# A change to a kernel

A Trainium2 kernel in raw Bass. Each change is traced through the code before it is run; then its result is given, and at the end why.

## The inputs

From the reference program:

~~~python
D_MODEL = 1024
BATCH = 1
SEQ = 256
DEPTH = 2
CHUNK = 64
N_MIXERS = 2
MIX_WIDTH = D_MODEL // 2
SGU_CHUNK = 128
SGU_HEADS = 4
SGU_HEAD_DIM = MIX_WIDTH // SGU_HEADS
CONV_WIDTH = 3
N_MEM = 256
XA_HEADS = 4
XA_HEAD_DIM = MIX_WIDTH // XA_HEADS
N_EXPERTS = 16
N_GROUPS = 4
GROUP_SIZE = N_EXPERTS // N_GROUPS
TOP_K = 2
D_EXPERT = D_MODEL // 2
N_A = (DEPTH + 1) // 2
N_B = DEPTH // 2
ALPHA = (2 * DEPTH) ** 0.25
BETA = (8 * DEPTH) ** -0.25
LN_EPS = 1e-5
H_A = 8
NOPE = 64
ROPE_D = 32
V_A = 64
Q_LORA = 256
KV_LORA = 128
W_A = H_A * V_A
H_B = 8
HD_B = 64
W_B = H_B * HD_B
H_C = 8
HD_C = 64
W_C = H_C * HD_C
DECAY_LORA = 64
AAA_LORA = 64
MV_LORA = 32
SHIFT_COLS = 3 * W_C + DECAY_LORA + AAA_LORA
ROPE_THETA = 10000.0
Q_BLOCK = 128
RWKV_DECAY_SCALE = 0.606531
GN_EPS = 64e-5
EPS = 1e-6
NEG_INF = -1e30
IN_SIZES = (Q_LORA, KV_LORA, ROPE_D, W_A,
            W_B, W_B, W_B, H_B, W_B,
            SHIFT_COLS, W_C,
            3 * D_MODEL)
IN_COLS = sum(IN_SIZES)
def setup_inputs(seed=0):
    out = dict(first_inputs(seed))
    for name, value in second_inputs(seed + 1).items():
        if name != "x":
            out[name + "_2"] = value
    return out
def setup_inputs(seed=0):
    import zlib
    import numpy as np
    out = dict(_drawn_inputs(seed))
    spreads = {}
    factors = {'sgu_ln_g': 3.352,
     'sgu_b': 2.82,
     'mla_qa_g_2': 8.0,
     'mla_kva_g_2': 8.0,
     'mla_q_g_2': 8.0,
     'mla_knope_g_2': 8.0,
     'mla_krope_g_2': 8.0,
     'fox_q_g_2': 8.0,
     'fox_k_g_2': 8.0,
     'rwkv_k_k_2': 4.502,
     'rwkv_lnx_g_2': 6.327,
     'rwkv_lnx_b_2': 6.379}
    for name, (base, spread) in spreads.items():
        noise = np.random.default_rng([zlib.crc32(name.encode()), seed]).standard_normal(out[name].shape)
        drawn = base * np.exp(spread * noise) if base else spread * noise
        out[name] = __import__('jax').numpy.asarray(drawn.astype(out[name].dtype))
    for name, factor in factors.items():
        out[name] = (out[name] * factor).astype(out[name].dtype)
    return out
~~~

## The kernel

This version passes the check below. Parts that the changes do not touch are left out, as marked.

~~~python
import concourse.bass as bass
from concourse import mybir
from contextlib import ExitStack
P = 128
T = 256
TT = T // P
D = 1024
KD = D // P
MIX = 512
KM = MIX // P
NHX = 4
XSCALE = P ** -0.5
NE, NG, GS = 16, 4, 4
F = 512
DEPTH = 2
# ... lines 16 to 18 left out
HC = 64
NOPE, ROPE, QK = 64, 32, 96
HALF = ROPE // 2
# ... lines 22 to 24 left out
DECAY = -0.606531
SLOT = 4096
# ... lines 27 to 33 stand in the diff
LOADS_FIRST = [[SLOT] * 9, [SLOT] * 6]
LOADS_SECOND = ([KD * LAT, SLOT, SLOT, 1536, 1024, SLOT, SLOT, SLOT, SLOT, SLOT, SLOT, KD * P] + [SLOT] * 4 +
                [SLOT // 2, SLOT] * 2 + [SLOT] * 5)
C_ID, C_STRICT, C_INCL, C_BLOCK, C_TRI, C_ONES, C_LEV = [P * n for n in range(7)]
# ... lines 38 to 51 left out
NROWA = R_RB + NE
ROWS = {}
NROWS = 0
for _name, _n in (("norm", D), ("qa", 256), ("kva", 128), ("q", QK), ("kn", NOPE), ("kr", ROPE), ("fq", HC),
                  ("fk", HC), ("bf", NH), ("lg", MIX), ("lb", MIX)):
# ... lines 57 to 62 stand in the diff
    AX = mybir.AxisListType.X
    MUL, ADD, SUB, MAX, MIN = ALU.mult, ALU.add, ALU.subtract, ALU.max, ALU.min
    ctx = ExitStack()
    with ctx:
# ... lines 67 to 69 left out
        def sem(name):
            if name not in semaphores:
                semaphores[name] = ctx.enter_context(nc.semaphore(name))
            return semaphores[name]
        def v3(ap, a):
# ... lines 75 to 84 stand in the diff
        rows = sb("rows", NROWS)
# ... lines 86 to 91 stand in the diff
            def __init__(self, at=0):
                self.at = at
            def __call__(self, *shape):
                n = 1
                for s in shape:
# ... lines 97 to 107 left out
        def mat(c):
            return cst[:, c:c + P]
        def mat4(c):
            return bc(mat(c).unsqueeze(1), P, 4, P)
        ident = mat(C_ID)
# ... lines 113 to 116 left out
        S_BN, S_MV, S_VAR, S_RSTD = small[:, 0:24], small[:, 24:28], small[:, 28:60], small[:, 60:92]
        S_MX, S_NM, S_SUM, S_RS = small[:, 92:108], small[:, 108:124], small[:, 124:140], small[:, 140:156]
        S_SC, S_SEL, S_COMB = small[:, 160:192], small[:, 192:224], small[:, 224:256]
        S_GSC, S_GRANK, S_RANK = small[:, 256:264], small[:, 264:272], small[:, 272:304]
        S_BIG, S_BIG2 = small[:, 304:432], small[:, 432:560]
# ... lines 122 to 127 stand in the diff
        rowa_sb = c1(NROWA)
        kT, vmem = c1(4, T), c1(TT, MIX)
        base1 = c1.at
        qT = c1(4, T)
        catT = c1(KD, T)
# ... lines 133 to 136 left out
        sgw = c1(4, P)
        xsc, xPT = c1(NHX, TT, T), c1(NHX, TT, T)
# ... lines 139 to 153 stand in the diff
        rlT, klT, vlT = sh[:, 0:4, :], sh[:, 4:8, :], sh[:, 8:12, :]
        lora_sb = c2(1152)
        wup, vdown, vup = lora_sb[:, 0:512], v3(lora_sb[:, 512:640], 4), lora_sb[:, 640:1152]
        wff_sb = c2(KD, NH)
# ... lines 158 to 188 left out
        def flat2(ap):
            return ap.rearrange("p a b -> p (a b)")
# ... lines 191 to 209 left out
        class Counts:
# ... lines 211 to 216 left out
            def sends(self, s):
                first = 1 if s in bank_free else 0
# ... lines 219 to 238 left out
        per_body = GS * PER_EXPERT
        @block.sync
        def _(sp):
            n = 0
            def load(src, width):
                nonlocal n
                if n >= RING:
                    sp.wait_ge(sem("ring_free"), n - RING + 1)
                s = n % RING
                sp.dma_start(ring[:, s * SLOT:s * SLOT + width], src).then_inc(sem(f"ring_full{s}"), 16)
                n += 1
            sp.dma_start(memT, memT0).then_inc(sem("memT_loaded"), 16)
            for i in range(DEPTH):
                at = 0
                for width in LOADS_FIRST[i]:
                    load((wfirst0, wfirst1)[i][:, at:at + width], width)
# ... lines 255 to 267 stand in the diff
                with sp.If(spilt > 0):
                    for s in range(per_body):
                        if s == 1:
# ... lines 271 to 277 stand in the diff
                    load(wsecond[l, :, at:at + width], width)
                    at += width
            sp.wait_ge(sem("x_ready"), 2 * DEPTH + DEPTH)
            sp.dma_start(out, x_nat).then_inc(sem("out_stored"), 16)
            sp.wait_ge(sem("out_stored"), 16)
        @block.gpsimd
        def _(pool):
# ... lines 285 to 287 left out
            pool.dma_start(sgw, sguT).then_inc(sem("par_loaded"), 16)
# ... lines 289 to 304 stand in the diff
                pool.dma_start(lora_sb, lora[l, :, :]).then_inc(sem("lora_loaded"), 16)
                pool.dma_start(wff_sb, wff[l, :, :, :]).then_inc(sem("lora_loaded"), 16)
        @block.tensor
        def _(pe_eng):
            pe = TensorCounts()
            def mark(ins, full):
                if full is not None:
                    ins.then_inc(bank_full[full], 1)
                elif pe.pending:
                    pe.pending -= 1
                    ins.then_inc(sem("ring_free"), 1)
            def mm(o, lhsT, rhs, start=True, stop=True, full=None, loose=False):
                mark(nc.tensor.matmul(o, lhsT, rhs, start=start, stop=stop, skip_group_check=loose), full)
            def tr(o, i, full=None):
                mark(nc.tensor.transpose(o, i, ident), full)
            def slot(width=SLOT):
# ... lines 321 to 325 left out
            def transpose_tokens(src, first, second):
                for g, b in enumerate((0, 5, 1, 6)):
                    tt, half = g // 2, g % 2
# ... lines 329 to 361 left out
            for i in range(DEPTH):
# ... lines 363 to 433 left out
                for tt in range(TT):
                    for k in range(KD):
                        mm(bank[:, tt * NE:(tt + 1) * NE], xT[:, k, tt * P:(tt + 1) * P], rwt[:, k, :],
                           start=k == 0, stop=k == KD - 1, full=5 if tt and k == KD - 1 else None)
                pe_eng.wait_ge(sem("group_ready"), pe.next("group_ready"))
# ... lines 439 to 445 stand in the diff
                pe_eng.wait_ge(sem("slots_ready"), pe.next("slots_ready"))
# ... lines 447 to 462 left out
                pe_eng.wait_ge(sem("spill_known"), i + 1)
# ... lines 464 to 480 stand in the diff
                    def up(e):
# ... lines 482 to 488 stand in the diff
                    def turn(e):
                        pe_eng.wait_ge(sem(kind + "h_ready"), one + (e + 1))
                        for k in range(KM):
                            ins = nc.tensor.transpose(banks[6][:, k * P:(k + 1) * P], hh[:, k * P:(k + 1) * P], ident)
                            if e < GS - 1 and k == 0:
                                ins.then_inc(sem(kind + "ring_free"), 1)
                        ins.then_inc(sem(kind + "hT_full"), 1)
# ... lines 496 to 509 stand in the diff
                        if n == 1:
                            ins.then_inc(sem(kind + "ring_free"), 1)
                        elif e == GS - 1:
                            ins.then_inc(sem(kind + "down_full"), 1)
                    gate(0)
                    up(0)
                    for e in range(1, GS):
                        gate(e)
                        turn(e - 1)
                        up(e)
                        down(e - 1, 0)
                        if e == GS - 1:
                            turn(e)
# ... lines 523 to 537 stand in the diff
                    for k in range(KD):
                        for tt in range(TT):
                            nc.tensor.matmul(banks[4 + k // 4][:, (k % 4) * P:(k % 4 + 1) * P], x_nat[:, tt, k * P:(k + 1) * P],
                                             pick[:, tt, 0, :], start=tt == 0, stop=tt == 1)
                    for tt in range(TT):
                        nc.tensor.matmul(banks[6][:, 0:GS], pick[:, tt, 0, :], S_C4[:, tt * GS:(tt + 1) * GS], start=tt == 0, stop=tt == 1)
                    for tt in range(TT):
                        ins = nc.tensor.transpose(banks[7][:, tt * P:(tt + 1) * P], pick[:, tt, 0, :], ident)
                    ins.then_inc(sem(kind + "gathered"), 1)
# ... lines 547 to 555 stand in the diff
                        mm(banks[b][:, :], put[:, b // 2, g, :], og[:, g, (b % 2) * 512:(b % 2 + 1) * 512], start=g == 0, stop=False, loose=True)
                with pe_eng.If(spilt > 0):
                    for b in range(4):
                        nc.tensor.matmul(banks[b][:, :], put_spill[:, b // 2, :], og_spill[:, (b % 2) * 512:(b % 2 + 1) * 512],
# ... lines 560 to 843 left out
        def _(act_eng):
# ... lines 845 to 857 left out
            for i in range(DEPTH):
# ... lines 859 to 862 left out
                for h in range(NHX):
                    act_eng.wait_ge(sem("max_ready"), act.next("max_ready"))
                    for tt in range(TT):
                        ins = nc.scalar.activation(xsc[:, h, tt, :], xsc[:, h, tt, :], ACT.Exp, bias=S_NM[:, h * TT + tt:h * TT + tt + 1],
# ... lines 867 to 879 left out
                else:
# ... lines 881 to 885 left out
                    nc.scalar.activation(S_MARK[:, 0:1], cgT[:, 3, 0:1], ACT.Copy).then_inc(sem("gelu_done"), act.sends(sem("gelu_done")))
# ... lines 887 to 894 left out
                act_eng.wait_ge(bank_full[5], act.next(("full", 5)))
                nc.scalar.activation(S_SC, banks[5][:, 0:TT * NE], ACT.Sigmoid).then_inc(bank_free[5], act.sends(bank_free[5]))
                act_eng.wait_ge(act.last, act.value)
                nc.scalar.activation(S_MARK[:, 1:2], S_SC[:, 0:1], ACT.Copy).then_inc(sem("scores_ready"), act.sends(sem("scores_ready")))
                for k, b in ((1, 5), (3, 6), (5, 7), (7, 5)):
                    copy_out(xg[:, :, k, :], b, v3(banks[b][:, :], NG))
                act_eng.wait_ge(act.last, act.value)
                nc.scalar.activation(S_MARK[:, 2:3], S_SC[:, 0:1], ACT.Silu).then_inc(sem("silu_done"), 1)
                for tt in range(TT):
# ... lines 904 to 939 stand in the diff
                    act_shift(5 + m, 2)
            def act_shift(b, tiles):
                if act.shifts:
                    act_eng.wait_ge(sem("shift_done"), act.next("shift_done"))
                act.shifts += 1
                act_eng.wait_ge(bank_full[b], act.next(("full", b)))
                nc.scalar.activation(pcol[:, 0:tiles, 1:T + 1], v3(banks[b][:, 0:tiles * T], tiles), ACT.Copy).then_inc(bank_free[b], act.sends(bank_free[b]))
                act_eng.wait_ge(act.last, act.value)
                nc.scalar.activation(S_MARK[:, 0:1], pcol[:, tiles - 1, T:T + 1], ACT.Copy).then_inc(sem("shift_in"), act.sends(sem("shift_in")))
# ... lines 949 to 955 left out
            def softmax():
                for half in range(2):
                    act_eng.wait_ge(sem("max_ready"), act.next("max_ready"))
                    for h in range(4):
                        for tt in range(TT):
                            at = half * 8 + tt * 4 + h
                            span = Pm[:, half * 4 + h, 0:P] if tt == 0 else Pm[:, half * 4 + h, P:3 * P]
                            ins = nc.scalar.activation(span, span, ACT.Exp, bias=S_NM[:, at:at + 1], accum_out=S_SUM[:, at:at + 1])
# ... lines 964 to 1043 left out
        def _(dve_eng):
# ... lines 1045 to 1078 left out
            for i in range(DEPTH):
# ... lines 1080 to 1140 left out
                        if n:
                            tile_stats(y_nat, tt)
# ... lines 1143 to 1148 stand in the diff
                dve_eng.wait_ge(dve.last, dve.value)
                pairs = v3(S_BIG[:, 0:48], TT * NG)
# ... lines 1151 to 1156 left out
                def ranks(vals, a, dst):
# ... lines 1158 to 1161 left out
                    v.tensor_tensor(v4(gt, a, GS), other, own, ALU.is_gt).then_inc(dve_step, dve.sends(dve_step))
                    v.tensor_tensor(v4(eq, a, GS), other, own, ALU.is_equal).then_inc(dve_step, dve.sends(dve_step))
                    dve_eng.wait_ge(dve.last, dve.value)
                    v.tensor_tensor(v3(eq, a), v3(eq, a), per_column(cst[:, C_TIE:C_TIE + GS * GS], a), MUL).then_inc(dve_step, dve.sends(dve_step))
# ... lines 1166 to 1190 left out
                v.tensor_tensor(v3(S_C4, TT), v3(S_C4, TT), per_channel(S_RS[:, 0:TT], GS), MUL).then_inc(sem("comb_ready"), dve.sends(sem("comb_ready")))
# ... lines 1192 to 1198 left out
                v.tensor_copy(spill_info[:, 1:2], S_CNT[:, 1:2]).then_inc(sem("spill_known"), dve.sends(sem("spill_known")))
                for k, b in ((0, 0), (2, 1), (4, 2), (6, 3)):
# ... lines 1201 to 1224 stand in the diff
                    dve_eng.wait_ge(sem(kind + "places"), 1)
# ... lines 1226 to 1234 stand in the diff
                    v.scalar_tensor_tensor(y_nat[:, b // 2, half], x_nat[:, b // 2, half], ALPHA, banks[b][:, :], MUL, ADD).then_inc(bank_free[b], dve.sends(bank_free[b]))
# ... lines 1236 to 1245 left out
            def mean_eps(at, n, width, eps, last):
                ins = v.tensor_scalar(S_VAR[:, at:at + n], S_VAR[:, at:at + n], 1.0 / width, eps, MUL, ADD)
                if last:
                    ins.then_inc(sem("var_ready"), dve.sends(sem("var_ready")))
                else:
                    ins.then_inc(dve_step, dve.sends(dve_step))
# ... lines 1252 to 1256 left out
            def rope(src, dst, nh):
# ... lines 1258 to 1261 left out
                lo, hi = src[:, :, :, 0:HALF], src[:, :, :, HALF:ROPE]
# ... lines 1263 to 1273 left out
            def shift(l, first, tiles, dcol=dcol):
# ... lines 1275 to 1277 left out
                for m in range(tiles):
                    mu = 12 + l * CP_LAYER + first + m
                    ins = v.scalar_tensor_tensor(sh[:, first + m, :], dcol[:, m, :], col[:, mu:mu + 1], pcol[:, m, 1:T + 1], MUL, ADD)
# ... lines 1281 to 1311 left out
            def merge_half(n):
                half = slice(n * 512, (n + 1) * 512)
# ... lines 1314 to 1323 left out
            def merge(first):
                dve_eng.wait_ge(sem("sgm_ready"), dve.next("sgm_ready"))
                for n in range(2):
                    for tt in range(TT):
                        b = n + 2 * tt
                        dve_eng.wait_ge(bank_full[b], dve.next(("full", b)))
                        half = slice(n * 512, (n + 1) * 512)
# ... lines 1331 to 1335 left out
            for l in range(DEPTH):
# ... lines 1337 to 1343 left out
                for tt in range(TT):
                    ins = v.scalar_tensor_tensor(y_nat[:, tt, :], x_nat[:, tt, :], S_RSTD[:, tt:tt + 1], rowv("norm"), MUL, MUL)
# ... lines 1346 to 1598 left out
                for n in range(2):
                    for tt in range(TT):
                        b = n + 2 * tt
                        dve_eng.wait_ge(bank_full[b], dve.next(("full", b)))
                        half = slice(n * 512, (n + 1) * 512)
# ... lines 1604 to 1626 left out
    for at, f in ((C_COS, np.cos), (C_SIN, np.sin)):
# ... lines 1628 to 1635 left out
def kernel(**inputs):
# ... lines 1637 to 1649 left out
        return np.ascontiguousarray(np.concatenate(parts, axis=1))
# ... lines 1651 to 1653 left out
    first = [cat([w_kv[0][0], w_in[0][2], w_in[0][0], w_in[0][1], w_kv[0][1], w_kv[1][0]] + w_o[0] + [w_kv[1][1]]),
             cat([w_in[1][3]] + w_in[1][0:3] + w_o[1])]
    moe = np.empty((DEPTH, NG, GS * PER_EXPERT, P, SLOT), np.float32)
# ... lines 1657 to 1659 left out
    at = np.cumsum([0, LAT, MIX, MIX, MIX, MIX, NH, MIX, MIX, MIX, MIX, 128, MIX])
    c_lat, c_ga, c_fq, c_fk, c_fv, c_ff, c_gb, c_r, c_k, c_v, c_wa, c_gc, c_mg = at
    second, ff, lora, cols, rows2 = [], [], [], [], []
    colp = [a["conv_w"][0].reshape(3, 4, P).transpose(2, 1, 0).reshape(P, 12)]
    for l in range(DEPTH):
        w = a["w_in_2"][l]
        def c(lo, n=MIX):
# ... lines 1667 to 1672 left out
        assert [p.shape[1] for p in parts] == LOADS_SECOND
        second.append(cat(parts))
        ff.append(c(c_ff, NH).reshape(P, KD, NH))
        lo = np.zeros((P, 1152), np.float32)
# ... lines 1677 to 1682 left out
        rows2.append(np.concatenate([a[n + "_2"][l] for n in ("norm_g", "mla_qa_g", "mla_kva_g", "mla_q_g", "mla_knope_g", "mla_krope_g",
                                                             "fox_q_g", "fox_k_g", "fox_b_f", "rwkv_lnx_g", "rwkv_lnx_b")]))
    tokens = a["x"][0]
# ... lines 1686 to 1692 stand in the diff
        "rows2": np.stack(rows2),
    }
    arrays = {k: np.ascontiguousarray(v) for k, v in arrays.items()}
# ... lines 1696 to 1702 left out
~~~

## The check

Each version is built for the chip and then run in the instruction-level simulator with its race detector on. The run must end, and the outputs must be finite and agree with the reference within bounds. A version can fail by a data race, a semaphore race, a deadlock, NaN or inf, wrong values, a read of memory that it has not written, or a refusal by the build. The simulator fills memory that was never written with NaN and refuses most reads of bytes that still belong to an earlier tile.

## Change 1, to the kernel above

~~~diff
--- before.py
+++ after.py
@@ -27,7 +27,13 @@
 RING = 4
 PER_EXPERT = 3
 HSIGS = NE + 1
-GSIGS = NG + 1
+GSIGS = 2 * (NG + 1)
+TSIGS = NG
+HALF_SLOT = SLOT // 2
+SPLITS = 3
+RAW = 2
+UNITS = 2 * NE * PER_EXPERT
+USIGS = UNITS + SPLITS
 GROUP_SLOTS = (("gate", 0), ("up", 0), ("gate", 1), ("up", 1), ("down", 0), ("gate", 2), ("up", 2), ("down", 1),
                ("gate", 3), ("up", 3), ("down", 2), ("down", 3))
 NDB = 5
@@ -57,6 +63,7 @@
     ROWS[_name] = (NROWS, _n)
     NROWS += _n
 def two_blocks(nc, x0, x0T, memT0, sguT, wfirst0, wfirst1, wmoe, wsecond, wff, lora, rw, consts, colp, rowa, lnrows, rows2, out):
+    wspill = wmoe.rearrange("l h (g s) p n -> l (h g) s p n", g=2)
     f32 = mybir.dt.float32
     ALU = mybir.AluOpType
     ACT = mybir.ActivationFunctionType
@@ -75,10 +82,19 @@
             return ap.rearrange("p (a b) -> p a b", a=a)
         def v4(ap, a, b):
             return ap.rearrange("p (a b c) -> p a b c", a=a, b=b)
+        f32r = mybir.dt.float32r
+        def reduced(name, at, *shape):
+            n = 1
+            for d in shape:
+                n *= d
+            ap = nc.alloc_sbuf_tensor_at(name, [P, n], f32r, offset=at)[:, :]
+            return v3(ap, shape[0]) if len(shape) == 2 else ap
+        ring_at = -(-nc.sbuf_base // 32) * 32
         ring = sb("ring", RING * SLOT)
         cst = sb("cst", NCONST)
         col = sb("col", NCOLP)
         x_nat = v3(sb("x_nat", TT * D), TT)
+        wide_at = -(-nc.sbuf_base // 32) * 32
         wide = sb("wide", SLOT)
         y_nat = v3(wide[:, 0:TT * D], TT)
         xT = v3(wide[:, TT * D:SLOT], KD)
@@ -86,6 +102,7 @@
         rwt = v3(sb("rwt", KD * NE), KD)
         small = sb("small", 640)
         ARENA = 24240
+        arena_at = -(-nc.sbuf_base // 32) * 32
         arena = sb("arena", ARENA)
         banks = [ctx.enter_context(nc.psum_tensor(f"bank{b}", [P, 512], f32)) for b in range(8)]
         class Carve:
@@ -122,6 +139,7 @@
         S_KEY, S_C4, S_CG, S_CNT = small[:, 560:568], small[:, 568:576], small[:, 576:592], small[:, 592:596]
         S_CGS, S_KMAX = small[:, 596:600], small[:, 604:606]
         spill_info = ctx.enter_context(nc.sbuf_tensor("spill_info", [P, 2], mybir.dt.int32))[:, :]
+        S_POOL = small[:, 608:610]
         S_MARK = small[:, 600:604]
         c1 = Carve()
         memT = c1(KD, T)
@@ -139,15 +157,29 @@
         bgT = uT
         ce = Carve(base1)
         xg = ce(NG, KD, P)
+        og_at = ce.at
+        og_spill = ce(D)
         og = ce(NG, D)
-        og_spill = ce(D)
+        og_flat = arena[:, og_at:ce.at]
         pick = ce(TT, NG, P)
         put = ce(TT, NG, P)
         put_spill = ce(TT, P)
         sg, hh = ce(F), ce(F)
-        hT = ce(2, KM, P)
+        hT_at = ce.at
+        hT_spill = ce(2, KM, P)
+        ce.at += 2 * F
+        hT_hi = [reduced(f"hT_hi{b}", arena_at + 4 * (hT_at + b * F), KM, P) for b in range(2)]
+        hT_lo = [reduced(f"hT_lo{b}", arena_at + 4 * (hT_at + (2 + b) * F), KM, P) for b in range(2)]
+        now_at = (0, ce.at)
+        ce.at += 2 * KD * P
+        assert ce.at <= ARENA
+        now_hi = [reduced(f"now_hi{b}", arena_at + 4 * now_at[b], KD, P) for b in range(2)]
+        now_lo = [reduced(f"now_lo{b}", arena_at + 4 * (now_at[b] + KD * P), KD, P) for b in range(2)]
+        spill_now = v3(arena[:, 0:KD * P], KD)
         spill_w = (wide, xg.rearrange("p g k t -> p (g k t)"))
-        xg_now = ce(KD, P)
+        split_at = (ring_at + 4 * RAW * SLOT, ring_at + 4 * (RAW + 1) * SLOT, wide_at)
+        w_hi = [reduced(f"w_hi{b}", split_at[b], HALF_SLOT) for b in range(SPLITS)]
+        w_lo = [reduced(f"w_lo{b}", split_at[b] + 4 * HALF_SLOT, HALF_SLOT) for b in range(SPLITS)]
         c2 = Carve()
         gates = c2(2, 4, T)
         sh = c2(13, T)
@@ -255,13 +287,14 @@
                     at += width
                     if n == RING:
                         sp.dma_start(x_nat, x0).then_inc(sem("x_loaded"), 16)
-                with sp.Fori(0, NG) as j:
-                    for s in range(per_body):
-                        sp.wait_ge(sem("ring_free"), j * per_body + (n + s - RING + 1))
-                        r = (n + s) % RING
+                sp.wait_ge(sem("ring_free"), n)
+                with sp.Fori(0, NG // 2) as j:
+                    for s in range(2 * per_body):
+                        sp.wait_ge(sem("lo_ready"), j * (4 * per_body) + (USIGS * i + 2 * s + 1))
+                        r = s % RAW
                         sp.dma_start(ring[:, r * SLOT:(r + 1) * SLOT],
-                                     wmoe[i, j, s, :, :]).then_inc(sem(f"ring_full{r}"), 16)
-                n += NE * PER_EXPERT
+                                     wmoe[i, j, s, :, :]).then_inc(sem(f"raw_full{r}"), 16)
+                sp.wait_ge(sem("split_free"), USIGS * (i + 1))
                 sp.wait_ge(sem("spill_known"), i + 1)
                 spilt = sp.value_load(spill_info[0:1, 0:1], min_val=0, max_val=NG)
                 group = sp.value_load(spill_info[0:1, 1:2], min_val=0, max_val=NG - 1)
@@ -271,7 +304,7 @@
                             sp.wait_ge(sem(f"spill{i}_gathered"), 1)
                         elif s:
                             sp.wait_ge(sem(f"spill{i}_ring_free"), s - 1)
-                        sp.dma_start(spill_w[s % 2], wmoe[i, bass.ds(group, 1), s, :, :]).then_inc(sem(f"spill{i}_ring_full{s % 2}"), 16)
+                        sp.dma_start(spill_w[s % 2], wspill[i, bass.ds(group, 1), s, :, :]).then_inc(sem(f"spill{i}_ring_full{s % 2}"), 16)
             for l in range(DEPTH):
                 at = 0
                 for width in LOADS_SECOND:
@@ -289,16 +322,20 @@
             pool.dma_start(rowa_sb, rowa[0, :].partition_broadcast(P)).then_inc(sem("par_loaded"), 16)
             pool.dma_start(col, colp).then_inc(sem("par_loaded"), 16)
             pool.dma_start(rwt, rw).then_inc(sem("par_loaded"), 16)
-            xg_flat, now_flat = xg.rearrange("p g k t -> p (g k t)"), xg_now.rearrange("p k t -> p (k t)")
             for n in range(2 * DEPTH):
                 if n:
                     pool.wait_ge(sem("x_ready"), n)
                 pool.dma_start(rows[:, 0:2 * D], lnrows[n, :].partition_broadcast(P)).then_inc(sem("rows_loaded"), 16)
                 if n % 2 == 0:
-                    with pool.Fori(1, NG) as j:
-                        pool.wait_ge(sem("h_ready"), j * GS + (HSIGS * (n // 2) + 1))
-                        pool.wait_ge(sem("silu_done"), j * GS + (HSIGS * (n // 2) + 1))
-                        nc.gpsimd.tensor_copy(now_flat, xg_flat[:, bass.ds(j * (KD * P), KD * P)]).then_inc(sem("tokens_ready"), 1)
+                    i = n // 2
+                    pool.wait_ge(sem("h_ready"), HSIGS * i + 1)
+                    pool.wait_ge(sem("silu_done"), HSIGS * i + 1)
+                    nc.gpsimd.memset(S_POOL[:, 0:1], 0.0).then_inc(sem("tokens_ready"), 1)
+                    for g in range(1, NG):
+                        pool.wait_ge(sem("h_ready"), HSIGS * i + 1 + GS * (g - 1))
+                        nc.gpsimd.tensor_copy(now_hi[g % 2], xg[:, g, :, :]).then_inc(sem("pool_step"), 1)
+                        pool.wait_ge(sem("pool_step"), (NG - 1) * i + g)
+                        nc.gpsimd.tensor_tensor(now_lo[g % 2], xg[:, g, :, :], now_hi[g % 2], SUB).then_inc(sem("tokens_ready"), 1)
             for l in range(DEPTH):
                 pool.wait_ge(sem("x_ready"), 2 * DEPTH + l)
                 pool.dma_start(rows, rows2[l, :].partition_broadcast(P)).then_inc(sem("rows_loaded"), 16)
@@ -439,7 +476,7 @@
                 pe_eng.wait_ge(bank_free[0], pe.reuse(0))
                 bank = banks[0]
                 chosen = [S_GRANK[:, tt * NG:(tt + 1) * NG] for tt in range(TT)]
-                mm(bank[:, 0:NG], mat(C_TRI), chosen[0])
+                nc.tensor.matmul(bank[:, 0:NG], mat(C_TRI), chosen[0], start=True, stop=True).then_inc(sem("split_free"), SPLITS)
                 for at, second in ((NG, C_TRI), (2 * NG, C_ONES)):
                     mm(bank[:, at:at + NG], mat(C_ONES), chosen[0], stop=False)
                     mm(bank[:, at:at + NG], mat(second), chosen[1], start=False, full=0 if at > NG else None)
@@ -464,17 +501,81 @@
                 spilt = pe_eng.value_load(spill_info[0:1, 0:1], min_val=0, max_val=NG)
                 for b in range(8):
                     pe_eng.wait_ge(bank_free[b], pe.used(b))
-                base = pe.slots
-                def group_products(kind, j, layer, slot_ready):
-                    one = j * GS + (HSIGS * layer + 1)
-                    turned = j * GS + NE * layer
+                def split_products(j, par):
+                    one = j * (2 * GS) + (HSIGS * i + GS * par + 1)
+                    place = [0]
+                    def unit():
+                        u = place[0]
+                        place[0] += 1
+                        pe_eng.wait_ge(sem("lo_ready"), j * (4 * per_body) + (USIGS * i + SPLITS + 2 * per_body * par + u + 1))
+                        return w_hi[u % SPLITS], w_lo[u % SPLITS]
+                    def free_before(ins):
+                        if place[0] > 1:
+                            ins.then_inc(sem("split_free"), 1)
+                    def three(o, hi, lo, k, whi, wlo, first, last):
+                        a = nc.tensor.matmul(o, hi[:, k, :], whi, start=first, stop=False)
+                        nc.tensor.matmul(o, hi[:, k, :], wlo, start=False, stop=False)
+                        return a, nc.tensor.matmul(o, lo[:, k, :], whi, start=False, stop=last)
+                    def hidden(bank):
+                        for half in range(2):
+                            whi, wlo = unit()
+                            for k in range(KM):
+                                cols = slice(k * F, (k + 1) * F)
+                                a, ins = three(bank[:, :], now_hi[par], now_lo[par], KM * half + k, whi[:, cols], wlo[:, cols],
+                                               half == 0 and k == 0, half == 1 and k == KM - 1)
+                                if k == 0:
+                                    free_before(a)
+                        return ins
+                    def gate(e):
+                        if e == 0:
+                            pe_eng.wait_ge(sem("tokens_ready"), j * 2 + (TSIGS * i + par + 1))
+                        pe_eng.wait_ge(sem("silu_done"), one + e)
+                        hidden(banks[5]).then_inc(sem("gate_full"), 1)
+                    def up(e):
+                        pe_eng.wait_ge(sem("h_ready"), one + e)
+                        hidden(banks[4]).then_inc(sem("up_full"), 1)
+                    def turn(e):
+                        pe_eng.wait_ge(sem("h_ready"), one + (e + 1))
+                        for k in range(KM):
+                            ins = nc.tensor.transpose(banks[6][:, k * P:(k + 1) * P], hh[:, k * P:(k + 1) * P], ident)
+                        ins.then_inc(sem("hT_full"), 1)
+                    def down(e, half):
+                        if half == 0:
+                            pe_eng.wait_ge(sem("hT_ready"), j * (2 * GS) + (NE * i + GS * par + e + 1))
+                            if e == 0:
+                                pe_eng.wait_ge(sem("og_ready"), j * 4 + (GSIGS * i + 2 * par + 2))
+                        whi, wlo = unit()
+                        for n in range(2):
+                            for k in range(KM // 2):
+                                cols = slice(k * D + n * 512, k * D + (n + 1) * 512)
+                                kt = KM // 2 * half + k
+                                a, ins = three(banks[(7, 3)[n]][:, :], hT_hi[e % 2], hT_lo[e % 2], kt, whi[:, cols], wlo[:, cols],
+                                               e == 0 and kt == 0, e == GS - 1 and kt == KM - 1)
+                                if n == 0 and k == 0:
+                                    free_before(a)
+                        if e == GS - 1 and half == 1:
+                            ins.then_inc(sem("split_free"), 1)
+                    gate(0)
+                    up(0)
+                    for e in range(1, GS):
+                        gate(e)
+                        turn(e - 1)
+                        up(e)
+                        down(e - 1, 0)
+                        if e == GS - 1:
+                            turn(e)
+                        down(e - 1, 1)
+                    down(GS - 1, 0)
+                    down(GS - 1, 1)
+                def spill_products(kind, slot_ready):
+                    one = 1
                     def gate(e):
                         w = slot_ready(GROUP_SLOTS.index(("gate", e)), KD)
                         if e == 0:
-                            pe_eng.wait_ge(sem(kind + "tokens_ready"), j + (NG * layer + 1))
+                            pe_eng.wait_ge(sem(kind + "tokens_ready"), 1)
                         pe_eng.wait_ge(sem(kind + "silu_done"), one + e)
                         for k in range(KD):
-                            ins = nc.tensor.matmul(banks[5][:, :], xg_now[:, k, :], w[:, k, :], start=k == 0, stop=k == KD - 1)
+                            ins = nc.tensor.matmul(banks[5][:, :], spill_now[:, k, :], w[:, k, :], start=k == 0, stop=k == KD - 1)
                             if e == 1 and k == 0:
                                 ins.then_inc(sem(kind + "ring_free"), 1)
                         ins.then_inc(sem(kind + "gate_full"), 1)
@@ -482,7 +583,7 @@
                         w = slot_ready(GROUP_SLOTS.index(("up", e)), KD)
                         pe_eng.wait_ge(sem(kind + "h_ready"), one + e)
                         for k in range(KD):
-                            ins = nc.tensor.matmul(banks[4][:, :], xg_now[:, k, :], w[:, k, :], start=k == 0, stop=k == KD - 1)
+                            ins = nc.tensor.matmul(banks[4][:, :], spill_now[:, k, :], w[:, k, :], start=k == 0, stop=k == KD - 1)
                             if e == 0 and k == 0:
                                 ins.then_inc(sem(kind + "ring_free"), 1)
                         ins.then_inc(sem(kind + "up_full"), 1)
@@ -496,14 +597,9 @@
                     def down(e, n):
                         if n == 0:
                             down.w = slot_ready(GROUP_SLOTS.index(("down", e)), KM)
-                            pe_eng.wait_ge(sem(kind + "hT_ready"), turned + (e + 1))
-                        if e == 0:
-                            if n == 0:
-                                pe_eng.wait_ge(sem(kind + "og0_ready"), j + (GSIGS * layer + 1))
-                            else:
-                                pe_eng.wait_ge(sem(kind + "og1_ready"), j + (GSIGS * layer + 1))
+                            pe_eng.wait_ge(sem(kind + "hT_ready"), e + 1)
                         for k in range(KM):
-                            ins = nc.tensor.matmul(banks[(7, 3)[n]][:, :], hT[:, e % 2, k, :], down.w[:, k, n * 512:(n + 1) * 512],
+                            ins = nc.tensor.matmul(banks[(7, 3)[n]][:, :], hT_spill[:, e % 2, k, :], down.w[:, k, n * 512:(n + 1) * 512],
                                                    start=e == 0 and k == 0, stop=e == GS - 1 and k == KM - 1)
                             if n == 0 and k == 0 and e < GS - 1:
                                 ins.then_inc(sem(kind + "ring_free"), 1)
@@ -523,15 +619,11 @@
                         down(e - 1, 1)
                     down(GS - 1, 0)
                     down(GS - 1, 1)
-                with pe_eng.Fori(0, NG) as j:
-                    def ring_slot(s, kt):
-                        n = base + s
-                        pe_eng.wait_ge(sem(f"ring_full{n % RING}"), j * (16 * per_body // RING) + 16 * (n // RING + 1))
-                        return v3(ring[:, (n % RING) * SLOT:(n % RING + 1) * SLOT], kt)
-                    group_products("", j, i, ring_slot)
-                pe.slots += NE * PER_EXPERT
-                pe_eng.wait_ge(sem("og0_ready"), GSIGS * (i + 1))
-                pe_eng.wait_ge(sem("og1_ready"), GSIGS * (i + 1))
+                pe_eng.wait_ge(sem("first_tokens"), i + 1)
+                with pe_eng.Fori(0, NG // 2) as j:
+                    split_products(j, 0)
+                    split_products(j, 1)
+                pe_eng.wait_ge(sem("og_ready"), GSIGS * (i + 1))
                 with pe_eng.If(spilt > 0):
                     kind = f"spill{i}_"
                     pe_eng.wait_ge(sem(kind + "slots_ready"), 1)
@@ -547,9 +639,9 @@
                     def spill_slot(s, kt):
                         pe_eng.wait_ge(sem(f"spill{i}_ring_full{s % 2}"), 16 * (s // 2 + 1))
                         return v3(spill_w[s % 2], kt)
-                    group_products(kind, 0, 0, spill_slot)
-                    pe_eng.wait_ge(sem(kind + "og0_ready"), 2)
-                    pe_eng.wait_ge(sem(kind + "og1_ready"), 2)
+                    spill_products(kind, spill_slot)
+                    pe_eng.wait_ge(sem(kind + "og0_ready"), 1)
+                    pe_eng.wait_ge(sem(kind + "og1_ready"), 1)
                 for b in range(4):
                     pe_eng.wait_ge(bank_free[b], pe.reuse(b))
                     for g in range(NG - 1):
@@ -904,36 +996,58 @@
                     copy_out(put[:, tt, :, :], 6 + tt, v3(banks[6 + tt][:, :], NG))
                 act_eng.wait_ge(sem("spill_known"), i + 1)
                 spilt = act_eng.value_load(spill_info[0:1, 0:1], min_val=0, max_val=NG)
-                nc.scalar.activation(S_MARK[:, 3:4], S_SC[:, 0:1], ACT.Copy).then_inc(sem("og0_ready"), 1)
-                def group_gates(kind, j, layer, sums):
-                    before = j * GS + NE * layer
+                def split_gates(j, par):
+                    before = j * (2 * GS) + (NE * i + GS * par)
+                    units = j * (4 * per_body) + (USIGS * i + 2 * per_body * par)
+                    def high(u):
+                        slot, half = u // 2, u % 2
+                        act_eng.wait_ge(sem(f"raw_full{slot % RAW}"), j * (16 * per_body) + 16 * (UNITS // 4 * i + per_body // 2 * par + slot // 2 + 1))
+                        act_eng.wait_ge(sem("split_free"), units + (u + 1))
+                        nc.scalar.activation(w_hi[u % SPLITS], ring[:, (slot % RAW) * SLOT + half * HALF_SLOT:(slot % RAW) * SLOT + (half + 1) * HALF_SLOT],
+                                             ACT.Copy).then_inc(sem("hi_ready"), 1)
                     def silu(e):
-                        act_eng.wait_ge(sem(kind + "gate_full"), before + (e + 1))
-                        act_eng.wait_ge(sem(kind + "h_ready"), before + (layer + 1 + e))
+                        act_eng.wait_ge(sem("gate_full"), before + (e + 1))
+                        act_eng.wait_ge(sem("h_ready"), before + (i + 1 + e))
+                        nc.scalar.activation(sg, banks[5][:, :], ACT.Silu).then_inc(sem("silu_done"), 1)
+                    def turned(e):
+                        act_eng.wait_ge(sem("hT_full"), before + (e + 1))
+                        nc.scalar.activation(hT_hi[e % 2], v3(banks[6][:, :], KM), ACT.Copy).then_inc(sem("hT_hi_ready"), 1)
+                    def sums_before(e):
+                        nc.scalar.activation(og_flat[:, bass.ds(j * (2 * D) + par * D, 512)], banks[7][:, :], ACT.Copy).then_inc(sem("og_ready"), 1)
+                    steps = {4: ((silu, 0), (sums_before, 0)), 8: ((silu, 1), (turned, 0)), 14: ((silu, 2), (turned, 1)),
+                             20: ((silu, 3), (turned, 2)), 23: ((turned, 3),)}
+                    for u in range(2 * per_body):
+                        for step, e in steps.get(u, ()):
+                            step(e)
+                        high(u)
+                act_eng.wait_ge(sem("h_ready"), HSIGS * i + 1)
+                nc.scalar.activation(now_hi[0], xg[:, 0, :, :], ACT.Copy).then_inc(sem("first_hi"), 1)
+                with act_eng.Fori(0, NG // 2) as j:
+                    split_gates(j, 0)
+                    split_gates(j, 1)
+                act_eng.wait_ge(sem("split_free"), USIGS * (i + 1))
+                nc.scalar.activation(og_flat[:, NG * D:NG * D + 512], banks[7][:, :], ACT.Copy).then_inc(sem("og_ready"), 1)
+                def spill_gates(kind, sums):
+                    for e in range(GS):
+                        act_eng.wait_ge(sem(kind + "gate_full"), e + 1)
+                        act_eng.wait_ge(sem(kind + "h_ready"), e + 1)
                         nc.scalar.activation(sg, banks[5][:, :], ACT.Silu).then_inc(sem(kind + "silu_done"), 1)
-                    def turned(e):
-                        act_eng.wait_ge(sem(kind + "hT_full"), before + (e + 1))
-                        nc.scalar.activation(hT[:, e % 2, :, :], v3(banks[6][:, :], KM), ACT.Copy).then_inc(sem(kind + "hT_ready"), 1)
-                    silu(0)
-                    for e in range(1, GS):
-                        silu(e)
-                        turned(e - 1)
-                    turned(GS - 1)
-                    act_eng.wait_ge(sem(kind + "down_full"), j + (NG * layer + 1))
+                        if e:
+                            act_eng.wait_ge(sem(kind + "hT_full"), e)
+                            nc.scalar.activation(hT_spill[:, (e - 1) % 2, :, :], v3(banks[6][:, :], KM), ACT.Copy).then_inc(sem(kind + "hT_ready"), 1)
+                    act_eng.wait_ge(sem(kind + "hT_full"), GS)
+                    nc.scalar.activation(hT_spill[:, (GS - 1) % 2, :, :], v3(banks[6][:, :], KM), ACT.Copy).then_inc(sem(kind + "hT_ready"), 1)
+                    act_eng.wait_ge(sem(kind + "down_full"), 1)
                     nc.scalar.activation(sums, banks[7][:, :], ACT.Copy).then_inc(sem(kind + "og0_ready"), 1)
-                og_flat = flat2(og)
-                with act_eng.Fori(0, NG) as j:
-                    group_gates("", j, i, og_flat[:, bass.ds(j * D, 512)])
                 with act_eng.If(spilt > 0):
                     kind = f"spill{i}_"
                     act_eng.wait_ge(sem(kind + "gathered"), 1)
                     for half in range(2):
-                        nc.scalar.activation(xg_now[:, 4 * half:4 * half + 4, :], v3(banks[4 + half][:, :], 4), ACT.Copy).then_inc(sem(kind + "copied"), 1)
+                        nc.scalar.activation(spill_now[:, 4 * half:4 * half + 4, :], v3(banks[4 + half][:, :], 4), ACT.Copy).then_inc(sem(kind + "copied"), 1)
                     nc.scalar.activation(S_CGS, banks[6][:, 0:GS], ACT.Copy).then_inc(sem(kind + "copied"), 1)
                     nc.scalar.activation(S_MARK[:, 2:3], S_SC[:, 0:1], ACT.Silu).then_inc(sem(kind + "silu_done"), 1)
-                    nc.scalar.activation(S_MARK[:, 3:4], S_SC[:, 0:1], ACT.Copy).then_inc(sem(kind + "og0_ready"), 1)
                     nc.scalar.activation(put_spill, v3(banks[7][:, 0:T], TT), ACT.Copy).then_inc(sem(kind + "tokens_ready"), 1)
-                    group_gates(kind, 0, 0, og_spill[:, 0:512])
+                    spill_gates(kind, og_spill[:, 0:512])
                 roots(2)
             def shifted_in(n):
                 for m in range(2):
@@ -1143,6 +1257,7 @@
                 dve_eng.wait_ge(sem("rows_loaded"), 16 * (2 * i + 1))
                 layer_norm(y_nat, x_nat, rows[:, 0:D], rows[:, D:2 * D], "x_first", "x_ready")
                 turned_x()
+                v.memset(S_BIG2[:, 1:2], 0.0).then_inc(sem("lo_ready"), SPLITS)
                 dve_eng.wait_ge(sem("scores_ready"), dve.next("scores_ready"))
                 sel4 = v3(S_SEL, TT * NG)
                 v.tensor_tensor(v3(S_SEL, TT), v3(S_SC, TT), per_column(rowa_sb[:, R_RB:R_RB + NE], TT), ADD).then_inc(dve_step, dve.sends(dve_step))
@@ -1201,24 +1316,48 @@
                     copy_out(xg[:, :, k, :], b, v3(banks[b][:, :], NG))
                 copy_out(S_CG, 4, banks[4][:, 0:NE])
                 dve_eng.wait_ge(dve.last, dve.value)
+                v.tensor_copy(S_BIG[:, 0:1], S_CG[:, 0:1]).then_inc(sem("h_ready"), 1)
                 dve_eng.wait_ge(sem("silu_done"), HSIGS * i + 1)
-                v.tensor_copy(xg_now, xg[:, 0, :, :]).then_inc(sem("tokens_ready"), 1)
-                v.tensor_copy(S_BIG[:, 0:1], S_CG[:, 0:1]).then_inc(sem("h_ready"), 1)
-                v.tensor_copy(S_BIG2[:, 0:1], S_CG[:, 0:1]).then_inc(sem("og1_ready"), 1)
+                dve_eng.wait_ge(sem("first_hi"), i + 1)
+                v.tensor_tensor(now_lo[0], xg[:, 0, :, :], now_hi[0], SUB).then_inc(sem("first_tokens"), 1)
                 dve_eng.wait_ge(sem("spill_known"), i + 1)
                 spilt = dve_eng.value_load(spill_info[0:1, 0:1], min_val=0, max_val=NG)
-                def group_sums(kind, j, layer, used, weight, sums):
-                    before = j * GS + NE * layer
+                def split_sums(j, par):
+                    before = j * (2 * GS) + (NE * i + GS * par)
+                    units = j * (4 * per_body) + (UNITS * i + 2 * per_body * par)
+                    def low(u):
+                        slot, half = u // 2, u % 2
+                        dve_eng.wait_ge(sem("hi_ready"), units + (u + 1))
+                        v.tensor_tensor(w_lo[u % SPLITS], ring[:, (slot % RAW) * SLOT + half * HALF_SLOT:(slot % RAW) * SLOT + (half + 1) * HALF_SLOT],
+                                        w_hi[u % SPLITS], SUB).then_inc(sem("lo_ready"), 1)
+                    def hidden(e):
+                        dve_eng.wait_ge(sem("up_full"), before + (e + 1))
+                        dve_eng.wait_ge(sem("silu_done"), before + (i + 2 + e))
+                        v.scalar_tensor_tensor(hh, banks[4][:, :], S_CG[:, bass.ds(j * (2 * GS) + (GS * par + e), 1)], sg, MUL, MUL).then_inc(sem("h_ready"), 1)
+                    def turned(e):
+                        dve_eng.wait_ge(sem("hT_hi_ready"), before + (e + 1))
+                        v.tensor_tensor(hT_lo[e % 2], v3(banks[6][:, :], KM), hT_hi[e % 2], SUB).then_inc(sem("hT_ready"), 1)
+                    def sums_before(e):
+                        v.tensor_copy(og_flat[:, bass.ds(j * (2 * D) + (par * D + 512), 512)], banks[3][:, :]).then_inc(sem("og_ready"), 1)
+                    steps = {6: (hidden, 0), 7: (sums_before, 0), 8: (turned, 0), 10: (hidden, 1), 14: (turned, 1), 16: (hidden, 2), 20: (turned, 2),
+                             22: (hidden, 3), 23: (turned, 3)}
+                    for u in range(2 * per_body):
+                        if u in steps:
+                            step, e = steps[u]
+                            step(e)
+                        low(u)
+                def spill_sums(kind, sums):
                     for e in range(GS):
-                        dve_eng.wait_ge(sem(kind + "up_full"), before + (e + 1))
-                        dve_eng.wait_ge(sem(kind + "silu_done"), before + (layer + 2 + e))
-                        v.scalar_tensor_tensor(hh, banks[4][:, :], weight(e), sg, MUL, MUL).then_inc(sem(kind + "h_ready"), 1)
-                    dve_eng.wait_ge(sem(kind + "ring_free"), j * per_body + used)
+                        dve_eng.wait_ge(sem(kind + "up_full"), e + 1)
+                        dve_eng.wait_ge(sem(kind + "silu_done"), e + 2)
+                        v.scalar_tensor_tensor(hh, banks[4][:, :], S_CGS[:, e:e + 1], sg, MUL, MUL).then_inc(sem(kind + "h_ready"), 1)
+                    dve_eng.wait_ge(sem(kind + "ring_free"), per_body)
                     v.tensor_copy(sums, banks[3][:, :]).then_inc(sem(kind + "og1_ready"), 1)
-                slots_before = sum(len(LOADS_FIRST[k]) for k in range(i + 1)) + NE * PER_EXPERT * i
-                og_flat = flat2(og)
-                with dve_eng.Fori(0, NG) as j:
-                    group_sums("", j, i, slots_before + per_body, lambda e: S_CG[:, bass.ds(j * GS + e, 1)], og_flat[:, bass.ds(j * D + 512, 512)])
+                with dve_eng.Fori(0, NG // 2) as j:
+                    split_sums(j, 0)
+                    split_sums(j, 1)
+                dve_eng.wait_ge(sem("split_free"), USIGS * (i + 1))
+                v.tensor_copy(og_flat[:, NG * D + 512:(NG + 1) * D], banks[3][:, :]).then_inc(sem("og_ready"), 1)
                 with dve_eng.If(spilt > 0):
                     kind = f"spill{i}_"
                     v.tensor_reduce(S_KMAX, v3(S_KEY, TT), AX, MAX).then_inc(sem(kind + "places"), 1)
@@ -1226,9 +1365,8 @@
                     v.tensor_tensor(pick[:, :, 0, :], per_column(cst[:, C_IOTA + P:C_IOTA + T], TT), per_channel(S_KMAX, P),
                                     ALU.is_equal).then_inc(sem(kind + "slots_ready"), 1)
                     v.tensor_copy(S_BIG[:, 0:1], S_KEY[:, 0:1]).then_inc(sem(kind + "h_ready"), 1)
-                    v.tensor_copy(S_BIG2[:, 0:1], S_KEY[:, 0:1]).then_inc(sem(kind + "og1_ready"), 1)
                     dve_eng.wait_ge(sem(kind + "copied"), 3)
-                    group_sums(kind, 0, 0, per_body, lambda e: S_CGS[:, e:e + 1], og_spill[:, 512:D])
+                    spill_sums(kind, og_spill[:, 512:D])
                 for b in range(4):
                     half = slice((b % 2) * 512, (b % 2 + 1) * 512)
                     dve_eng.wait_ge(bank_full[b], dve.next(("full", b)))
@@ -1686,7 +1824,7 @@
     arrays = {
         "x0": tokens.reshape(TT, P, D).transpose(1, 0, 2), "x0T": tokens.T.reshape(KD, P, T).transpose(1, 0, 2),
         "memT0": a["mem"][0].T.reshape(KD, P, T).transpose(1, 0, 2), "sguT": a["sgu_w"][0].transpose(2, 0, 1),
-        "wfirst0": first[0], "wfirst1": first[1], "wmoe": moe, "wsecond": np.stack(second), "wff": np.stack(ff),
+        "wfirst0": first[0], "wfirst1": first[1], "wmoe": moe.reshape(DEPTH, NG // 2, 2 * GS * PER_EXPERT, P, SLOT), "wsecond": np.stack(second), "wff": np.stack(ff),
         "lora": np.stack(lora), "rw": tiles(a["router_w"]).reshape(P, KD, NE), "consts": constants(), "colp": np.concatenate(colp, axis=1),
         "rowa": np.concatenate([a["sgu_ln_g"][0], a["sgu_ln_b"][0], a["sgu_b"][0].reshape(-1), a["router_b"]])[None],
         "lnrows": np.stack([np.concatenate([a[g][i], a[b][i]]) for i in range(DEPTH) for g, b in (("ln1_g", "ln1_b"), ("ln2_g", "ln2_b"))]),
~~~

### Trace

1. Hunks in order.
- Constants: `GSIGS` = 10, `TSIGS` = 4, `SPLITS` = 3, `RAW` = 2, `UNITS` = 96, `USIGS` = 99.
- `wspill` is a regrouped view of `wmoe`.
- Float32r aliases are placed over ring slots 2 and 3, over `wide`, and over arena parts (`now_hi/lo`, `hT_hi/lo`).
- `og_spill` moves before `og`; `S_POOL` is new.
- SP streams raw slots into ring 0 and 1 under `lo_ready`.
- Pool builds `now_hi/lo` for groups 1 to 3.
- PE: the `C_TRI` matmul adds 3 to `split_free`; `split_products` issues three products per tile; the spill path becomes separate.
- ACT: `split_gates`. DVE: `split_sums` and a memset adding 3 to `lo_ready`.
- Host: `moe` is reshaped to (2, 2, 24, P, SLOT).

2. Space. `ce` starts at `base1` = 2048 + NROWA + 1024 + 1024. The `rowa` array holds 512+512+512+16 = 1552 words, so `base1` is about 5648. Adding xg 4096, og_spill 1024, og 4096, pick 1024, put 1024, put_spill 256, sg and hh 1024, hT 2048 and now 2048 gives 22288. `assert ce.at <= ARENA` (24240) holds. `hT_lo[1]` ends at `hT_at + 4*F`, inside its 2048 words. `w_lo[1]` ends exactly at ring slot 4, and `w_lo[2]` fills the second half of `wide`.

3. Is `now_hi[0]`/`now_lo[0]` at arena word 0 on live data? It is `memT`, 2048 words. Layer 1 loads no `w_kv`: `w_kv[1][1]` is the last entry of `first[0]`. PE reads `memT` before the gather matmuls, and ACT writes only after `h_ready` >= 17i+1, which DVE raises after copying gathered banks. The matmuls complete in program order, so this is ordered.

4. Does `ring_free` ever reach `n`? In the old body the increments per group were gate 1, up 1, turn 3, down 3+4 = 12, and DVE waited for `slots_before + per_body`, so the count was already `slots_before` (9, then 15 without MoE slots) at the start. The router `mm` calls drain any pending mark, so replacing the `C_TRI` `mm` loses none. SP's and PE's slot counts both drop 48, keeping `ring_full` phases aligned.

5. Raw streaming. SP waits for `lo_ready` >= 99i+48j+2s+1. Trip s=0 needs 1 and s=1 needs 3, both met by the memset's 3. Trip s=2 needs 5, which is 3 plus both halves of slot 0. Trip s=23, j=1 needs 95 = 3+92, which is slot 45 finished. `low(u)` waits for `hi_ready`, so ACT's read is over too. `raw_full` per buffer: 24 loads per layer, 12 per j, 6 per group, matching `UNITS // 4 * i + per_body // 2 * par`.

6. Split buffers. `high(u)` waits for `split_free` >= 99i+24g+u+1; u=0..2 use the initial 3. u=3 needs unit 0 released by unit 1's first matmul. Each group gives 23 plus the closing one, total 24, so the layer ends at 99. Since 24 divides by 3, buffer numbering carries across groups. PE waits `99i+3+24g+u+1`, exactly low(u). Buffer 2 overlays `xT`; its PE router reads precede the `C_TRI` matmul. Later `y_nat` writes by DVE follow the wait for 99(i+1), as do SP's next loads.

7. Weight order. PE consumes gate0, up0, gate1, up1, down0 as units 0–9, then gate2, up2, down1, then gate3, up3, down2, down3 as units 16–23: this is `GROUP_SLOTS` with two halves each. A gate half is four rows of 512; a down half is two rows of 1024, `kt = 2*half + k`. Each matmul is at most 512 wide, one bank.

8. Can the hand-placed steps deadlock?
- ACT at u=4 needs gate0, units 0 and 1, already split.
- DVE at u=6 needs up0 (units 2,3) and silu0.
- ACT at u=8 needs gate1 (4,5), hidden0 and turn0; high(7) needed only unit 5 started.
- DVE at u=8 follows ACT's `turned`, which precedes high(8).
- DVE at u=10 needs units 6,7. PE's down0 needs hT_ready(0) and units 8,9, all earlier.
- ACT at 14 needs gate2 (10,11); high(13) needs unit 11 started, which needs silu1 at 8.
- DVE at 16 needs up2 (12,13) and silu2.
- ACT at 20 needs gate3 (16,17), and DVE follows with turned2 before low(20).
- At the end: high(22) needs unit 20 started, which comes before turn3. DVE at 22 needs only up3 and silu3, then PE does turn3, ACT at 23 copies it, and high(23) needs unit 21, next after turn3. DVE at 23 then finishes turned3.

No cycle appears. The next group's high(0) needs only unit 22 started.

9. Counts of the hidden path. `h_ready` gets 1+16 = 17 = `HSIGS`; `silu_done` likewise. For g=3, PE gate0 waits 17i+13. Bank 5 is protected by silu(e-1), bank 4 by hidden(e-1). Bank 6: `turn(1)` follows down(0), which waited for DVE's `hT_ready`; turn(3) follows down(2,0), which waited for `hT_ready` of 2. ACT reads bank 6 before DVE through `hT_hi_ready`. hT double buffers: turn(2) comes after down(0). `hh`: up(e) follows turn(e-1), so hidden(e) cannot overwrite early.

10. Tokens. Pool writes `now[0]` for g=2 at `h_ready` >= 17i+5, so group 0's ups are finished; g=3 waits 17i+9. The second Pool op waits on `pool_step` 3i+g. `tokens_ready` is 1+3 = 4. For group 0, PE waits for `first_tokens`; the DVE subtraction there waits for `first_hi` and for ACT's odd `xg` columns through `silu_done`.

11. Sums. Group 0 copies stale but finite banks 7 and 3 into `og_spill`; group g writes og[g-1], and the final copies write og[3]. ACT's copy follows `gate_full` of this group, so the previous down is complete; DVE's follows `up_full`. `og_ready` is raised by ACT and DVE, in either order. Can PE's wait be met by a wrong pair? At 10i+2g+2 every increment possible so far is required, because neither engine reaches the next group's copy until PE passes. The final 10(i+1) needs both closing copies.

12. Operands. Pool touches SBUF only; DVE subtractions take at most one PSUM input (bank 6), as the Trainium skill's PSUM page demands. Matmul operands are float32r on both sides, written under that dtype by ACT, DVE or Pool. The Trainium skill does not say how the builder judges float32r aliases.

13. Same-engine neighbours: the memset of `S_BIG2[:, 1:2]` raises only `lo_ready`, but DVE is strict FIFO and later waits on `dve.last` follow newer DVE ops before that scratch is reused in the printed lines. The moved `S_BIG` copy follows `dve_eng.wait_ge(dve.last, dve.value)`.

14. Spill path. `(h g)` is contiguous, so the view is sound. Removed og0/og1 pre-waits are replaced by `og_ready` before the If; final waits drop from 2 to 1, matching the removed marks. `spill_now` is written after `gathered`, when PE is past `now_hi[0]`. `hT_spill` over `hT_hi` is also past use.

15. Nothing found stands. The riskiest new access is `w_hi[u % SPLITS]` over ring slots and `wide`, closed by `act_eng.wait_ge(sem("split_free"), units + (u + 1))`. The remaining doubt is builder treatment of the aliases and the two-writer `og_ready`. The forecast is a pass.

Verdict before the run: it passes the check (chance of passing: 75 in 100).

### Result

The version passed the check.

## Why change 1 passed

A near version was refused by the build:

~~~text
ValueError: I-814 (InstTensorCopy): ins[0], tensor 'bank7', is in PSUM, which the Pool engine (nc.gpsimd) cannot read or write, and the compiler refuses it. Issue this instruction on nc.vector or nc.scalar, or give it a tensor in SBUF
  line 1833, in kernel: two_blocks(nc, *aps, out)
  line 314, in two_blocks: @block.gpsimd
  line 340, in _: nc.gpsimd.tensor_copy(og[:, g, 0:512], banks[7][:, :]).then_inc(sem("og_ready"), 1)
~~~

From that version to this one (the hunks that bear on the fault; one other is left out):

~~~diff
--- before.py
+++ after.py
@@ -28,5 +28,5 @@
 PER_EXPERT = 3
 HSIGS = NE + 1
-GSIGS = 2 * NG + 1
+GSIGS = 2 * (NG + 1)
 TSIGS = NG
 HALF_SLOT = SLOT // 2
@@ -158,6 +158,8 @@
         ce = Carve(base1)
         xg = ce(NG, KD, P)
+        og_at = ce.at
+        og_spill = ce(D)
         og = ce(NG, D)
-        og_spill = ce(D)
+        og_flat = arena[:, og_at:ce.at]
         pick = ce(TT, NG, P)
         put = ce(TT, NG, P)
@@ -330,15 +332,9 @@
                     pool.wait_ge(sem("silu_done"), HSIGS * i + 1)
                     nc.gpsimd.memset(S_POOL[:, 0:1], 0.0).then_inc(sem("tokens_ready"), 1)
-                    nc.gpsimd.memset(S_POOL[:, 1:2], 0.0).then_inc(sem("og_ready"), 1)
-                    for g in range(NG):
-                        if g + 1 < NG:
-                            pool.wait_ge(sem("h_ready"), HSIGS * i + 1 + GS * g)
-                            nc.gpsimd.tensor_copy(now_hi[(g + 1) % 2], xg[:, g + 1, :, :]).then_inc(sem("pool_step"), 1)
-                            pool.wait_ge(sem("pool_step"), (NG - 1) * i + g + 1)
-                            nc.gpsimd.tensor_tensor(now_lo[(g + 1) % 2], xg[:, g + 1, :, :], now_hi[(g + 1) % 2], SUB).then_inc(sem("tokens_ready"), 1)
-                        pool.wait_ge(sem("down_full"), NG * i + g + 1)
-                        nc.gpsimd.tensor_copy(og[:, g, 0:512], banks[7][:, :]).then_inc(sem("og_ready"), 1)
-                        pool.wait_ge(sem("split_free"), USIGS * i + SPLITS + 2 * per_body * (g + 1))
-                        nc.gpsimd.tensor_copy(og[:, g, 512:D], banks[3][:, :]).then_inc(sem("og_ready"), 1)
+                    for g in range(1, NG):
+                        pool.wait_ge(sem("h_ready"), HSIGS * i + 1 + GS * (g - 1))
+                        nc.gpsimd.tensor_copy(now_hi[g % 2], xg[:, g, :, :]).then_inc(sem("pool_step"), 1)
+                        pool.wait_ge(sem("pool_step"), (NG - 1) * i + g)
+                        nc.gpsimd.tensor_tensor(now_lo[g % 2], xg[:, g, :, :], now_hi[g % 2], SUB).then_inc(sem("tokens_ready"), 1)
             for l in range(DEPTH):
                 pool.wait_ge(sem("x_ready"), 2 * DEPTH + l)
@@ -548,5 +544,5 @@
                             pe_eng.wait_ge(sem("hT_ready"), j * (2 * GS) + (NE * i + GS * par + e + 1))
                             if e == 0:
-                                pe_eng.wait_ge(sem("og_ready"), j * 4 + (GSIGS * i + 2 * par + 1))
+                                pe_eng.wait_ge(sem("og_ready"), j * 4 + (GSIGS * i + 2 * par + 2))
                         whi, wlo = unit()
                         for n in range(2):
@@ -1017,5 +1013,7 @@
                         act_eng.wait_ge(sem("hT_full"), before + (e + 1))
                         nc.scalar.activation(hT_hi[e % 2], v3(banks[6][:, :], KM), ACT.Copy).then_inc(sem("hT_hi_ready"), 1)
-                    steps = {4: ((silu, 0),), 8: ((silu, 1), (turned, 0)), 14: ((silu, 2), (turned, 1)),
+                    def sums_before(e):
+                        nc.scalar.activation(og_flat[:, bass.ds(j * (2 * D) + par * D, 512)], banks[7][:, :], ACT.Copy).then_inc(sem("og_ready"), 1)
+                    steps = {4: ((silu, 0), (sums_before, 0)), 8: ((silu, 1), (turned, 0)), 14: ((silu, 2), (turned, 1)),
                              20: ((silu, 3), (turned, 2)), 23: ((turned, 3),)}
                     for u in range(2 * per_body):
@@ -1028,4 +1026,6 @@
                     split_gates(j, 0)
                     split_gates(j, 1)
+                act_eng.wait_ge(sem("split_free"), USIGS * (i + 1))
+                nc.scalar.activation(og_flat[:, NG * D:NG * D + 512], banks[7][:, :], ACT.Copy).then_inc(sem("og_ready"), 1)
                 def spill_gates(kind, sums):
                     for e in range(GS):
@@ -1338,5 +1338,7 @@
                         dve_eng.wait_ge(sem("hT_hi_ready"), before + (e + 1))
                         v.tensor_tensor(hT_lo[e % 2], v3(banks[6][:, :], KM), hT_hi[e % 2], SUB).then_inc(sem("hT_ready"), 1)
-                    steps = {6: (hidden, 0), 8: (turned, 0), 10: (hidden, 1), 14: (turned, 1), 16: (hidden, 2), 20: (turned, 2),
+                    def sums_before(e):
+                        v.tensor_copy(og_flat[:, bass.ds(j * (2 * D) + (par * D + 512), 512)], banks[3][:, :]).then_inc(sem("og_ready"), 1)
+                    steps = {6: (hidden, 0), 7: (sums_before, 0), 8: (turned, 0), 10: (hidden, 1), 14: (turned, 1), 16: (hidden, 2), 20: (turned, 2),
                              22: (hidden, 3), 23: (turned, 3)}
                     for u in range(2 * per_body):
@@ -1355,4 +1357,6 @@
                     split_sums(j, 0)
                     split_sums(j, 1)
+                dve_eng.wait_ge(sem("split_free"), USIGS * (i + 1))
+                v.tensor_copy(og_flat[:, NG * D + 512:(NG + 1) * D], banks[3][:, :]).then_inc(sem("og_ready"), 1)
                 with dve_eng.If(spilt > 0):
                     kind = f"spill{i}_"
~~~

The easiest place to break was the evacuation of the expert sums from PSUM banks 7 and 3. The near version gave it to Pool: `nc.gpsimd.tensor_copy(og[:, g, 0:512], banks[7][:, :])`. The builder refused that instruction, which it lists as I-814, because Pool cannot read or write PSUM. The message states the rule, and the Trainium skill's PSUM page says the same.

Here `sums_before` does the work: ACT copies bank 7 and DVE copies bank 3, both legal readers. Pool's compute instructions in the printed lines stay in SBUF, on `S_POOL`, `xg`, `now_hi` and `now_lo`.

Each copy sits one group late. ACT's, at u=4, follows `silu` 0, whose `gate_full` wait puts the previous group's downs behind it. DVE's, at u=7, follows `hidden` 0 and its `up_full` wait. Group 0's copy has no sums to take, so it lands in `og_spill`, now carved just before `og`; group g then fills og[g-1], and the copies after the loop, behind `split_free` >= 99(i+1), fill og[3].

PE may not restart banks 7 and 3 until `og_ready` reaches 10i+2g+2. That counts both copies of every group so far, and `GSIGS` = 2*(4+1) = 10 includes the closing pair.

On a chip. No chip run of this version is shown, and a pass in the simulator leaves that open.

The trace in hindsight. The forecast was right. Steps 11 and 12 decided it: the late copies with their `og_ready` counts, and "Pool touches SBUF only", the property the near version lacked.

The pass settles, for the builder and simulator only, the two doubts of step 15: the float32r aliases and the two-writer `og_ready`. Step 15 ranked the `w_hi` overlay as riskiest; the near run points at the PSUM copies instead.

Steps resting on left-out lines: step 2 for `NROWA`, step 3 for PE's last `memT` reads, step 4 for pending marks, and step 13 for later uses of `S_BIG2`.

To carry over. When a change moves the evacuation of PSUM sums to another engine, check first that the engine can reach PSUM, then that the producer's wait before restarting those banks counts every copy.
